# A change to a kernel

A Trainium2 kernel in Tile for eight cores. Each change is traced through the code before it is run; then its result is given, and at the end why.

## The inputs

From the reference program:

~~~python
D_MODEL = 2048
BATCH = 1
SEQ = 256
DEPTH = 2
HEAD_DIM = 128
GRID_W = 64
BLOCK = 128
EPS = 1e-6
NEG_INF = -1e30
NA_HEADS = 8
NA_WIN_R = 8
NA_WIN_C = 16
GQ_HEADS = 8
GKV_HEADS = 2
ROPE_BASE = 10000.0
DIL_GROUPS = ((128, 1), (512, 4), (2048, 16))
DIL_HEADS_PER_GROUP = 4
DIL_HEADS = 12
ALIBI_MAX_EXP = 8.0
WA = NA_HEADS * HEAD_DIM
WB_Q = GQ_HEADS * HEAD_DIM
WB_KV = GKV_HEADS * HEAD_DIM
WC = DIL_HEADS * HEAD_DIM
WC_OUT = DIL_HEADS_PER_GROUP * HEAD_DIM
SPLIT_SIZES = (WA, WA, WA, WB_Q, WB_KV, WB_KV, WC, WC, WC, WA, WB_Q, WC_OUT, 3 * D_MODEL)
N_IN = WA * 4 + WB_Q * 2 + WB_KV * 2 + WC * 3 + WC_OUT + 3 * D_MODEL
kernel_name = "hybrid_gated_parallel_encoder"
_drawn_inputs = setup_float32
def setup_float32(seed: int = 0) -> dict:
    key = jax.random.key(0)
    ks = jax.random.split(key, 12)
    f32 = jnp.float32
    return {
        "x": jax.random.normal(ks[0], (BATCH, SEQ, D_MODEL), f32),
        "pre_norm_g": 1.0 + 0.02 * jax.random.normal(ks[1], (DEPTH, D_MODEL), f32),
        "w_in": jax.random.normal(ks[2], (DEPTH, D_MODEL, N_IN), f32) * D_MODEL ** -0.5,
        "b_gate": 0.1 * jax.random.normal(ks[3], (DEPTH, 3 * D_MODEL), f32),
        "q_norm_g": 1.0 + 0.02 * jax.random.normal(ks[4], (DEPTH, HEAD_DIM), f32),
        "k_norm_g": 1.0 + 0.02 * jax.random.normal(ks[5], (DEPTH, HEAD_DIM), f32),
        "rpb": 0.1 * jax.random.normal(ks[6], (DEPTH, NA_HEADS, 2 * NA_WIN_R - 1, 2 * NA_WIN_C - 1), f32),
        "w_branch_a": jax.random.normal(ks[7], (DEPTH, WA, D_MODEL), f32) * WA ** -0.5,
        "w_branch_b": jax.random.normal(ks[8], (DEPTH, WB_Q, D_MODEL), f32) * WB_Q ** -0.5,
        "w_branch_c": jax.random.normal(ks[9], (DEPTH, WC_OUT, D_MODEL), f32) * WC_OUT ** -0.5,
        "w_out": jax.random.normal(ks[10], (DEPTH, D_MODEL, D_MODEL), f32) * D_MODEL ** -0.5,
        "post_norm_g": 1.0 + 0.02 * jax.random.normal(ks[11], (DEPTH, D_MODEL), f32),
    }
def setup_float32(seed=0):
    import zlib
    import numpy as np
    out = dict(_drawn_inputs(seed))
    spreads = {}
    factors = {'q_norm_g': 8.0, 'k_norm_g': 8.0}
    for name, (base, spread) in spreads.items():
        noise = np.random.default_rng([zlib.crc32(name.encode()), seed]).standard_normal(out[name].shape)
        drawn = base * np.exp(spread * noise) if base else spread * noise
        out[name] = __import__('jax').numpy.asarray(drawn.astype(out[name].dtype))
    for name, factor in factors.items():
        out[name] = (out[name] * factor).astype(out[name].dtype)
    return out
def setup_inputs():
    return {k: jnp.asarray(v).astype(jnp.bfloat16) for k, v in setup_float32(0).items()}
~~~

## The kernel

This version passes the check below. Parts that the changes do not touch are left out, as marked.

~~~python
import contextlib
import ml_dtypes
import numpy as np
import concourse.bass as bass
from concourse import mybir
BF = mybir.dt.bfloat16
F32 = mybir.dt.float32
F16 = mybir.dt.float16
ALU = mybir.AluOpType
ACTF = mybir.ActivationFunctionType
AX = mybir.AxisListType
RG = [list(range(8))]
D = 2048
EPS = 1e-6
SCALE = 128.0 ** -0.5
NEG = -1e30
# ... lines 17 to 26 left out
def _consts():
    cb = np.zeros((128, 512), np.float32)
# ... lines 29 to 39 left out
    cb[:, 256:512] = np.tile(np.where(ok, 0.0, NEG), (2, 4))
    cf = np.zeros((128, 1024), np.float32)
# ... lines 42 to 66 left out
def kernel(tc, ins, outs):
# ... lines 68 to 73 left out
    cb_d = nc.inline_tensor(cbn, name="k_cb")
    cf_d = nc.inline_tensor(cfn, name="k_cf")
    dt_d = nc.inline_tensor(dtn, name="k_dt")
    sl_d = nc.inline_tensor(sln, name="k_sl")
    pid = nc.partition_id()
    half = pid % 2
    sp = pid // 2
# ... lines 81 to 90 left out
    with contextlib.ExitStack() as es:
# ... lines 92 to 95 left out
        cpool = es.enter_context(tc.sbuf_pool(name="cpool", bufs=1))
        wpool = es.enter_context(tc.sbuf_pool(name="wpool", bufs=1))
        ring = es.enter_context(tc.sbuf_pool(name="ring", bufs=3))
        apool = es.enter_context(tc.sbuf_pool(name="apool", bufs=1))
        tpool = es.enter_context(tc.sbuf_pool(name="tpool", bufs=1))
        fpool = es.enter_context(tc.sbuf_pool(name="fpool", bufs=5))
        pp = es.enter_context(tc.psum_pool(name="pp", bufs=3))
        pa = es.enter_context(tc.psum_pool(name="pa", bufs=5))
        def mmt():
            return pp.tile([128, 512], F32, name="mm")
        def att(dt=F32):
            return pa.tile([128, 512 if dt == F32 else 1024], dt, name="at")
# ... lines 108 to 111 left out
        def open_block(outs_, n):
            box["st"] = contextlib.ExitStack()
            box["cc"] = box["st"].enter_context(
                tc.collective(replica_groups=RG, shared_outs=[t[:] for t in outs_], sems=n)
            )
            box["i"] = 0
        def exchange(dst, src, a2a=False, gate=False):
            cc = box["cc"]
            sem = cc.sems[box["i"]]
            box["i"] += 1
            kw = {"rearrange": PAT_A2A} if a2a else {"repeat": PAT_AG if len(src.shape) == 2 else "R p a f -> S p R a f"}
            inc = cc.remote_dma_broadcast_einops(dst, src, remote_sem=sem, **kw)
            g = nc.gpsimd.memset(gtile[:, 0:1], 0.0) if gate else None
            cc.wait_inc(sem, inc, acquire=[dst])
            return g
        wv_in = [w_in[l].rearrange("(k p) n -> p k n", p=128) for l in range(2)]
        def load_c(l, qs, gate=None):
# ... lines 129 to 139 left out
        def load_col(l, name, col, gate=None):
# ... lines 141 to 143 left out
        def load_5(l, gate=None):
            return load_col(l, "w5", (pid % 4) * 128 + quad * 4608 + 4096, gate)
        def load_k(l):
            t = wpool.tile([128, 4, 128], BF, name="wk")
            nc.sync.dma_start(out=t[:], in_=wv_in[l][:, bass.ds((pid % 4) * 4, 4), bass.ds(quad * 128 + 4096, 128)])
            return t
        def load_a(l, qs, gate=None):
            r = []
            col = sp * 1024 + (pid // 6) * 6144 + half * 512
            for q in qs:
                t = wpool.tile([128, 4, 512], BF, name=f"wa{q}")
                after(nc.sync.dma_start(out=t[:], in_=wv_in[l][:, 4 * q : 4 * q + 4, bass.ds(col, 512)]), gate)
                r.append(t)
            return r
        def load_g(l, b, gate=None):
            t = ring.tile([128, 16, 256], BF, name="w")
            after(
                nc.sync.dma_start(out=t[:], in_=wv_in[l][:, :, bass.ds(pid * 256 + 11776 + b * D, 256)]), gate
            )
            return t
        def load_b(l, gate=None):
            wab = ring.tile([128, 16, 256], BF, name="w")
            wbc = wpool.tile([128, 4, 256], BF, name="wbc")
            r = []
            for b in range(3):
                t = wbc[:, :, :] if b == 2 else wab[:, 8 * b : 8 * b + 8, :]
                after(nc.sync.dma_start(out=t, in_=wbr[b][l].rearrange("(k p) n -> p k n", p=128)), gate)
                r.append(t)
            return r
        def load_o(l, gate=None):
            t = ring.tile([128, 16, 256], BF, name="w")
            after(nc.sync.dma_start(out=t[:], in_=w_out[l].rearrange("(k p) n -> p k n", p=128)), gate)
            return t
        xn = apool.tile([128, 2, D], BF, name="xn")
        xv = ins["x"][0].rearrange("(h p) d -> p h d", p=128)
        cb = cpool.tile([128, 512], BF, name="cb")
        cf = cpool.tile([128, 1024], F32, name="cf")
# ... lines 181 to 190 stand in the diff
        nc.gpsimd.dma_start(out=rowsB[18:20, :], in_=ins["k_norm_g"][:, :])
        bgv = ins["b_gate"].rearrange("l (b n) -> (l b) n", b=3)
        for kk in range(2):
            nc.gpsimd.dma_start(
                out=rowsB[4 + 6 * kk : 10 + 6 * kk, :], in_=bgv[:, bass.ds(pid * 256 + kk * 128, 128)]
            )
        Wc = load_c(0, range(4))
        W5 = load_5(0)
# ... lines 199 to 204 stand in the diff
        one1 = cpool.tile([128, 1], BF, name="one1")
        nc.vector.memset(one1[:], 1.0)
        mhalf = cpool.tile([128, 4], F32, name="mhalf")
        nc.vector.memset(mhalf[:], -0.5)
# ... lines 209 to 236 stand in the diff
        ]
        for h in range(2):
            for q in range(4):
                for kk in range(4):
                    k = 4 * q + kk
                    nc.tensor.transpose(
                        tps[q][:, kk, h * 128 : h * 128 + 128], xn[:, h, k * 128 : k * 128 + 128], ident
                    )
            if h == 0:
                colp = att(BF)
# ... lines 247 to 253 stand in the diff
        psr0_ = att()
        for h in range(2):
            dg = tpool.tile([128, 128], F32, name=f"diag{h}")
            nc.vector.tensor_scalar(out=dg[:], in0=identf, scalar1=rs0[:, h : h + 1], scalar2=None, op0=ALU.mult)
# ... lines 258 to 263 stand in the diff
        for k in range(16):
# ... lines 265 to 287 stand in the diff
            cp2 = att(BF)
            nc.tensor.transpose(cp2[:, 0:32], rowsB[:, :], ident[0:32, 0:32])
            nc.vector.tensor_copy(out=cols[:, 32:64], in_=cp2[:, 0:32])
            nc.vector.tensor_scalar(out=bgh[:], in0=cols[:, 36:48], scalar1=0.5, scalar2=None, op0=ALU.mult)
        def setup_bias():
            for l in range(2):
                pj = att()
                nc.tensor.matmul(
                    pj[:], lhsT=cb[:, 128:256], rhs=skew[:, l, :, :].rearrange("p a f -> p (a f)"), start=True, stop=True
                )
                for hh in range(2):
                    nc.vector.scalar_tensor_tensor(
                        out=biasA[:, l, hh * 256 : hh * 256 + 256],
                        in0=pj[:, hh * 256 : hh * 256 + 256],
                        scalar=1.0 / SCALE,
                        in1=cb[:, 256:512],
                        op0=ALU.mult,
                        op1=ALU.add,
                    )
        def silu2(z, dst, tag):
            n = dst.shape[-1]
            th = tpool.tile([128, 256], F32, name="th" + tag)
            nc.scalar.activation(th[:, 0:n], z, ACTF.Tanh, scale=0.5)
            nc.vector.scalar_tensor_tensor(out=dst, in0=th[:, 0:n], scalar=1.0, in1=z, op0=ALU.add, op1=ALU.mult)
        def vnat(vts, name):
            n = len(vts)
            v = tpool.tile([128, n * 2, 128], F16, name=name)
            pv = att(F16)
            for g, vt in enumerate(vts):
                for kb in range(2):
                    o = (g * 2 + kb) * 128
                    nc.tensor.transpose(pv[:, o : o + 128], vt[:, kb * 128 : kb * 128 + 128], identh[:])
            nc.scalar.copy(out=v[:].rearrange("p a f -> p (a f)"), in_=pv[:, 0 : n * 256])
            return v
        def soft(S, nh, nkeys, vfn, zs, dst, scale, tag):
# ... lines 323 to 334 left out
            for h in range(nh):
                nc.scalar.activation(
# ... lines 337 to 339 left out
                    bias=nm[:, h : h + 1],
                    scale=SCALE if scale is None else scale[:, h : h + 1],
                    accum_out=sm[:, h : h + 1],
# ... lines 343 to 371 left out
            while zs not in ready:
                yield
            nc.vector.scalar_tensor_tensor(
                out=dst, in0=py[:, 0:w], scalar=0.25, in1=ready[zs][:], op0=ALU.mult, op1=ALU.mult
            )
        def proj(ps, w, src, start=True, stop=True, f0=0, fn=256):
            for k in range(16):
                nc.tensor.matmul(
                    ps, lhsT=w[:, k, :], rhs=src[:, k, :], start=(start and k == 0), stop=(stop and k == 15)
                )
                if k % 8 == 7:
                    yield
        ready = {}
        x1v = x0T[:].bitcast(F16)
        st = None
        for l in range(2):
            ready.clear()
            recC = apool.tile([128, 8, 256], F16, name="recC")
            all5 = apool.tile([128, 8, 256], F16, name="all5")
            recA = apool.tile([128, 8, 256], F16, name="recA")
            yA = apool.tile([128, 8, 256], F16, name="yA")
            yB = apool.tile([128, 8, 256], F16, name="yB")
            yC = apool.tile([128, 8, 128], F16, name="yC")
            mall = [apool.tile([128, 8, 2, 128], F16, name=f"mall{h}") for h in range(2)]
            dsts = [recC, all5, recA, yA, yB, yC] + mall
# ... lines 397 to 409 stand in the diff
                    nc.tensor.matmul(
                        psc[s // 2][:, (s % 2) * 256 : (s % 2) * 256 + 256],
                        lhsT=Wc[k // 4][:, k % 4, s * 128 : s * 128 + 128],
                        rhs=hT[:, k, :],
                        start=(k == 0 and s % 2 == 0),
                        stop=(k == 15 and s % 2 == 1),
                    )
            sendC = apool.tile([128, 8, 256], F16, name="sendC")
# ... lines 418 to 424 stand in the diff
                    )
            gC = exchange(recC[:], sendC[:], a2a=True, gate=(l == 1))
            if l == 1:
                Wz = load_col(1, "wz", sp * 128 + 11264, gC)
            ps5 = mmt()
            for _ in proj(ps5[:, 0:256], W5, hT):
                pass
            send5 = apool.tile([128, 256], F16, name="send5")
            nc.scalar.copy(out=send5[:], in_=ps5[:, 0:256])
            g5 = exchange(all5[:], send5[:], gate=True)
# ... lines 435 to 447 stand in the diff
            def units():
                nonlocal Wg, Wc, Wb
                psa = [mmt(), mmt()]
                for k in range(16):
                    for s in range(4):
                        nc.tensor.matmul(
                            psa[s // 2][:, (s % 2) * 256 : (s % 2) * 256 + 256],
                            lhsT=Wa[k // 4][:, k % 4, s * 128 : s * 128 + 128],
                            rhs=hT[:, k, :],
# ... lines 457 to 459 left out
                    if k % 2 == 1 and k < 15:
                        yield
                for s in range(2):
                    eng = nc.vector.tensor_copy if s == 0 else nc.scalar.copy
                    eng(out=sendA[:, bass.ds(half * 4 + 2 * s, 2), :], in_=psa[s][:].rearrange("p (a f) -> p a f", a=2))
                gA = exchange(recA[:], sendA[:], a2a=True, gate=(l == 1))
                if l == 1:
                    Wg += [load_g(1, 1, gA), load_g(1, 2, gA)]
                yield
                if l == 0:
                    psk = att()
                    for part in range(2):
                        hsrc = (hT, hlo)[part]
                        for k in range(4):
                            nc.tensor.matmul(
                                psk[:, 0:256],
                                lhsT=Wk[:, k, :],
                                rhs=hsrc[:, bass.ds((pid % 4) * 4 + k, 1), :].rearrange("p o f -> p (o f)"),
# ... lines 478 to 495 left out
                psz = mmt()
                for k in range(16):
                    nc.tensor.matmul(
                        psz[:, 0:128],
                        lhsT=Wz[:, k, :],
                        rhs=hT[:, k, bass.ds(half * 128, 128)],
# ... lines 502 to 504 left out
                szc = tpool.tile([128, 128], F32, name="szc")
                silu2(psz[:, 0:128], szc[:], "c")
                ready["c"] = szc
                yield
                psb = mmt()
                yield from proj(psb[:, 0:256], Wzb, hT)
                szb = tpool.tile([128, 256], F32, name="szb")
                silu2(psb[:, 0:256], szb[:], "b")
                ready["b"] = szb
                for b in range(3):
                    ps = mmt()
                    for k in range(16):
                        for s in range(2):
                            nc.tensor.matmul(
                                ps[:, s * 256 : s * 256 + 256],
                                lhsT=Wg[b][:, k, s * 128 : s * 128 + 128],
                                rhs=hT[:, k, :],
                                start=(k == 0 and s == 0),
                                stop=(k == 15 and s == 1),
                            )
                        if k % 4 == 3 and k < 15:
                            yield
# ... lines 527 to 533 stand in the diff
                    yield
            def chain_b():
                while "q" not in ready:
                    yield
                qb32 = ready["q"]
                sq = fpool.tile([128, 512], F32, name="f2k")
                qn = fpool.tile([128, 512], F32, name="f2k")
                qr = fpool.tile([128, 2, 256], F32, name="f2k")
                rq = tpool.tile([128, 4], F32, name="rq")
                rsc = tpool.tile([128, 2], F32, name="rsc")
                for s in range(2):
                    if s == 1:
                        while box["round"] < kround:
                            yield
                        src = tpool.tile([128, 256], F32, name="kb32")
                        flat = lambda i: kall[:, bass.ds(quad * 4 + i, 1), :].rearrange("p o f -> p (o f)")
                        if l == 0:
                            nc.vector.tensor_tensor(out=src[:], in0=flat(0), in1=flat(1), op=ALU.add)
                            nc.vector.tensor_tensor(out=src[:], in0=src[:], in1=flat(2), op=ALU.add)
                            nc.vector.tensor_tensor(out=src[:], in0=src[:], in1=flat(3), op=ALU.add)
                        else:
                            nc.vector.tensor_copy(
                                out=src[:], in_=all5[:, bass.ds(quad, 1), :].rearrange("p o f -> p (o f)")
                            )
                    else:
                        src = qb32
                    sl_ = slice(s * 256, s * 256 + 256)
                    nc.scalar.activation(sq[:, sl_], src[:], ACTF.Square)
                    nc.vector.tensor_scalar(
                        out=qn[:, sl_],
                        in0=src[:],
                        scalar1=cols[:, 48 + 2 * s + l : 49 + 2 * s + l],
# ... lines 566 to 586 left out
                    else:
                        nc.vector.tensor_tensor(out=sq[:, sl_], in0=sq[:, sl_], in1=qn[:, sl_], op=ALU.add)
                        dgs = []
                        for h in range(2):
                            dg = tpool.tile([128, 128], F32, name=f"diag{h}")
# ... lines 592 to 612 left out
                def vf():
                    vbT = tpool.tile([128, 256], F16, name="vbT")
                    nc.vector.tensor_copy(
                        out=vbT[:], in_=all5[:, bass.ds(quad + 2, 1), :].rearrange("p o f -> p (o f)")
                    )
                    return vnat([vbT[:]], "vb")
                ysb = apool.tile([128, 256], F16, name="ysb")
                yield from soft(pS[:].rearrange("p (h f) -> p h f", h=2), 2, 256, vf, "b", ysb[:], rsc, "b")
                box["gB"] = exchange(yB[:], ysb[:], gate=True)
            def chain_c():
                pS0, pS1 = att(), att()
                SC = tpool.tile([128, 1, 768], F32, name="SC")
                for g in range(3):
                    o = pS0[:, g * 256 : g * 256 + 256] if g < 2 else pS1[:, 0:256]
                    nc.tensor.matmul(
                        o, lhsT=recC[:, g, bass.ds(half * 128, 128)], rhs=recC[:, 3 + g, :], start=True, stop=True
                    )
                    nc.vector.scalar_tensor_tensor(
                        out=SC[:, 0, g * 256 : g * 256 + 256],
                        in0=dtab[:, g * 256 : g * 256 + 256],
                        scalar=slp[:, g : g + 1],
                        in1=o,
                        op0=ALU.mult,
                        op1=ALU.add,
                    )
                yield
                def vf():
                    vcT = tpool.tile([128, 256], F16, name="vcT")
                    nc.vector.tensor_copy(
                        out=vcT[:], in_=all5[:, bass.ds(sp + 4, 1), :].rearrange("p o f -> p (o f)")
                    )
                    return vnat([recC[:, 6, :], recC[:, 7, :], vcT[:]], "vc")
                ysc = apool.tile([128, 128], F16, name="ysc")
# ... lines 646 to 651 stand in the diff
                    in_=recA[:].rearrange("p (t u) f -> p t u f", u=2)[:, :, bass.ds(quad, 1), :].rearrange(
                        "p t o f -> p t (o f)"
                    ),
                )
                sza = tpool.tile([128, 256], F32, name="sza")
                ready["a"] = sza
                yield
                pS = att()
                for h in range(2):
                    nc.tensor.matmul(
                        pS[:, h * 256 : h * 256 + 256],
                        lhsT=hA[:, 0, h * 128 : h * 128 + 128],
                        rhs=hA[:, 1, :],
# ... lines 665 to 667 left out
                SA = fpool.tile([128, 512], F32, name="f2k")
                nc.vector.tensor_tensor(out=SA[:], in0=pS[:], in1=biasA[:, l, :], op=ALU.add)
                silu2(hA[:, 3, :], sza[:], "a")
                yield
                ysa = apool.tile([128, 256], F16, name="ysa")
                yield from soft(
# ... lines 674 to 676 left out
                    lambda: vnat([hA[:, 2, :]], "va"),
# ... lines 678 to 681 left out
                )
                exchange(yA[:], ysa[:])
            tg = apool.tile([128, 3, 2, 256], F32, name="tg")
            Wb = None
            fill = units()
            for _ in range(4 if l else 9):
# ... lines 688 to 694 stand in the diff
            rnd = 0
            done = False
            while live or starts or not done:
                box["round"] = rnd
                if rnd in starts:
# ... lines 700 to 707 left out
            if l == 1:
                x1n = apool.tile([128, 2, D], F16, name="hT")
                for h in range(2):
                    for q in range(4):
                        tp = pp.tile([128, 512], F16, name="mm")
                        for kk in range(4):
                            k = 4 * q + kk
                            nc.tensor.transpose(
                                tp[:, kk * 128 : kk * 128 + 128], x1v[:, k, h * 128 : h * 128 + 128], identh[:]
                            )
                        (nc.scalar.copy if q % 2 else nc.vector.tensor_copy)(
                            out=x1n[:, h, q * 512 : q * 512 + 512], in_=tp[:]
# ... lines 720 to 766 stand in the diff
                usends, sqss = [], []
                def stats(h):
                    pst = att()
                    for s in range(3):
                        for blk in range(2):
                            nc.tensor.matmul(
                                pst[:, s : s + 1],
                                lhsT=sqss[h][:, s, blk * 128 : blk * 128 + 128],
                                rhs=one1[:],
# ... lines 776 to 784 stand in the diff
                    for k in range(16):
                        for s in range(2):
                            nc.tensor.matmul(
                                po[:, s * 128 : s * 128 + 128],
                                lhsT=Wo[:, k, s * 128 : s * 128 + 128],
                                rhs=mall[h][:, k // 2, k % 2, :],
                                start=(k == 0 and s == 0),
                                stop=(k == 15 and s == 1),
                            )
                    usend = apool.tile([128, 2, 128], F16, name=f"usend{h}")
                    for s in range(2):
# ... lines 796 to 804 stand in the diff
                    nc.scalar.activation(sqs[:, 0, :], po[:, 0:256], ACTF.Square)
                    nc.vector.tensor_tensor(
                        out=sqs[:, 1, :].rearrange("p (a f) -> p a f", a=2),
                        in0=usend[:],
                        in1=x0T[:, bass.ds(pid * 2, 2), hs],
# ... lines 810 to 867 stand in the diff
                    po = mmt()
                    for k in range(16):
                        nc.tensor.matmul(
                            po[:, 0:256],
                            lhsT=mall[h][:, k // 2, k % 2, :],
                            rhs=Wo[:, k, :],
                            start=(k == 0),
# ... lines 875 to 881 stand in the diff
                    exchange(fall[h][:], fsend[:])
                box["st"].close()
                ov = out[0].rearrange("(h p) d -> p h d", p=128)
                for h in range(2):
                    r3 = tpool.tile([128, 1], F32, name=f"a1{h}")
                    nc.vector.tensor_reduce(
                        out=r3[:], in_=fall[h][:, :, 128:129].rearrange("p r f -> p f r"), axis=AX.X, op=ALU.add
                    )
                    rstd_of(r3[:], r3[:])
# ... lines 891 to 904 stand in the diff
~~~

## The check

Each version is built for the chip and then run in the instruction-level simulator with its race detector on. The run must end, and the outputs must be finite and agree with the reference within bounds. A version can fail by a data race, a semaphore race, a deadlock, NaN or inf, wrong values, a read of memory that it has not written, or a refusal by the build. The simulator fills memory that was never written with NaN and refuses most reads of bytes that still belong to an earlier tile. Tile gives a tile its slot at its first write; tiles of one tag take their slots in the order in which the code first writes them, while other ready work may be reordered; a deadlock over slots is found when the kernel is built.

## Change 1, to the kernel above

~~~diff
--- before.py
+++ after.py
@@ -181,10 +181,10 @@
         rowsA = cpool.tile([32, 128], BF, name="rowsA")
         rowsB = cpool.tile([32, 128], BF, name="rowsB")
         nc.sync.dma_start(out=xn[:, 0, :], in_=xv[:, 0, :])
+        nc.sync.dma_start(out=cb[:], in_=cb_d[:, :])
+        nc.sync.dma_start(out=xn[:, 1, :], in_=xv[:, 1, :])
         nc.sync.dma_start(out=rowsA[:], in_=ins["pre_norm_g"].rearrange("l (k p) -> (l k) p", p=128))
-        nc.scalar.dma_start(out=cb[:], in_=cb_d[:, :])
-        nc.scalar.dma_start(out=xn[:, 1, :], in_=xv[:, 1, :])
-        nc.scalar.dma_start(out=cf[:, 0:512], in_=cf_d[:, 0:512])
+        nc.sync.dma_start(out=cf[:, 0:512], in_=cf_d[:, 0:512])
         nc.vector.memset(rowsB[:], 0.0)
         nc.gpsimd.dma_start(out=rowsB[0:4, :], in_=ins["post_norm_g"].rearrange("l (k p) -> (l k) p", p=128))
         nc.gpsimd.dma_start(out=rowsB[16:18, :], in_=ins["q_norm_g"][:, :])
@@ -199,6 +199,23 @@
         Wa = load_a(0, range(4))
         Wk = load_k(0)
         Wq = load_col(0, "wq", pid * 128 + 3072)
+        nc.sync.dma_start(out=cf[:, 512:1024], in_=cf_d[:, 512:1024])
+        dtab = cpool.tile([128, 768], BF, name="dtab")
+        nc.sync.dma_start(out=dtab[:], in_=dt_d[bass.ds(half, 1), :, :].rearrange("o p f -> (o p) f"))
+        slp = cpool.tile([128, 4], F32, name="slp")
+        nc.sync.dma_start(out=slp[:], in_=sl_d[bass.ds(sp, 1), :, :].rearrange("o p f -> (o p) f"))
+        skew = tpool.tile([128, 2, 2, 256], BF, name="SC")
+        rt = ins["rpb"][:, :, :, :]
+        for l in range(2):
+            for hh in range(2):
+                for r2 in range(2):
+                    r = 2 * hh + r2
+                    src = bass.AP(rt.tensor, l * 465 + (7 - r) * 31 - 48, [[1, 64], [31, 4], [1, 64]])
+                    nc.sync.dma_start(
+                        out=skew[r2 * 64 : r2 * 64 + 64, l, hh, :].rearrange("p (a c) -> p a c", a=4), in_=src
+                    )
+        g2row = cpool.tile([128, 256], BF, name="g2row")
+        nc.sync.dma_start(out=g2row[:], in_=ins["post_norm_g"][1:2, :].to_broadcast([128, 256]))
         ident = cb[:, 0:128]
         identf = cf[:, 0:128]
         onesf = cf[:, 128:256]
@@ -209,28 +226,29 @@
         warm = cpool.tile([128, 1], F32, name="warm")
         nc.scalar.activation(warm[:], mhalf[:, 0:1], ACTF.Tanh)
         sendA = apool.tile([128, 8, 256], F16, name="sendA")
-        nc.vector.memset(sendA[:], 0.0)
+        nc.gpsimd.memset(sendA[:], 0.0)
         def rstd_of(dst, src):
             n = dst.shape[-1]
             nc.vector.tensor_scalar(out=dst, in0=src, scalar1=1.0 / D, scalar2=EPS, op0=ALU.mult, op1=ALU.add)
             nc.gpsimd.tensor_tensor(out=dst, in0=dst, in1=mhalf[:, 0:n], op=ALU.pow)
         junk = apool.tile([128, D], BF, name="mall0")
         junk2 = apool.tile([128, D], BF, name="mall1")
-        sxp = cpool.tile([128, 2], F32, name="sxp")
+        sxp = cpool.tile([128, 4], F32, name="sxp")
         sx = cpool.tile([128, 2], F32, name="sx")
-        nc.scalar.activation(junk[:], xn[:, 0, :], ACTF.Square, accum_out=sx[:, 0:1])
-        nc.scalar.activation(junk2[:, 0:1024], xn[:, 1, 0:1024], ACTF.Square, accum_out=sxp[:, 0:1])
+        for h, jk in enumerate((junk, junk2)):
+            nc.scalar.activation(
+                jk[:, 0:1024], xn[:, h, 0:1024], ACTF.Square, accum_out=sxp[:, h : h + 1]
+            )
+            nc.vector.scalar_tensor_tensor(
+                out=jk[:, 1024:2048],
+                in0=xn[:, h, 1024:2048],
+                scalar=1.0,
+                in1=xn[:, h, 1024:2048],
+                op0=ALU.mult,
+                op1=ALU.mult,
+                accum_out=sxp[:, 2 + h : 3 + h],
+            )
         identh = cpool.tile([128, 128], F16, name="identh")
-        nc.vector.tensor_copy(out=identh[:], in_=ident)
-        nc.vector.scalar_tensor_tensor(
-            out=junk2[:, 1024:2048],
-            in0=xn[:, 1, 1024:2048],
-            scalar=1.0,
-            in1=xn[:, 1, 1024:2048],
-            op0=ALU.mult,
-            op1=ALU.mult,
-            accum_out=sxp[:, 1:2],
-        )
         x0T = apool.tile([128, 16, 256], BF, name="x0T")
         tps = [
             pp.tile([128, 4, 256], BF, name="mm") if q < 2 else pa.tile([128, 4, 256], BF, name="at") for q in range(4)
@@ -247,7 +265,7 @@
                 nc.tensor.transpose(colp[:, 0:32], rowsA[:, :], ident[0:32, 0:32])
                 cols = cpool.tile([128, 64], F32, name="cols")
                 nc.vector.tensor_copy(out=cols[:, 0:32], in_=colp[:, 0:32])
-        nc.vector.tensor_tensor(out=sx[:, 1:2], in0=sxp[:, 0:1], in1=sxp[:, 1:2], op=ALU.add)
+        nc.vector.tensor_tensor(out=sx[:], in0=sxp[:, 0:2], in1=sxp[:, 2:4], op=ALU.add)
         rs0 = cpool.tile([128, 2], F32, name="rs0")
         rstd_of(rs0[:], sx[:])
         nc.scalar.copy(out=x0T[:, 0:4, :], in_=tps[0][:])
@@ -258,6 +276,7 @@
             nc.tensor.matmul(psr0_[:, h * 128 : h * 128 + 128], lhsT=onesf, rhs=dg[:], start=True, stop=True)
         rb0 = tpool.tile([128, 256], F32, name="rb0")
         nc.vector.tensor_copy(out=rb0[:], in_=psr0_[:, 0:256])
+        nc.vector.tensor_copy(out=identh[:], in_=ident)
         for q in range(1, 4):
             nc.scalar.copy(out=x0T[:, 4 * q : 4 * q + 4, :], in_=tps[q][:])
         hT = apool.tile([128, 16, 256], F16, name="hT")
@@ -265,23 +284,6 @@
             nc.vector.scalar_tensor_tensor(
                 out=hT[:, k, :], in0=x0T[:, k, :], scalar=cols[:, k : k + 1], in1=rb0[:], op0=ALU.mult, op1=ALU.mult
             )
-        nc.gpsimd.dma_start(out=cf[:, 512:1024], in_=cf_d[:, 512:1024])
-        dtab = cpool.tile([128, 768], BF, name="dtab")
-        nc.gpsimd.dma_start(out=dtab[:], in_=dt_d[bass.ds(half, 1), :, :].rearrange("o p f -> (o p) f"))
-        slp = cpool.tile([128, 4], F32, name="slp")
-        nc.gpsimd.dma_start(out=slp[:], in_=sl_d[bass.ds(sp, 1), :, :].rearrange("o p f -> (o p) f"))
-        skew = tpool.tile([128, 2, 2, 256], BF, name="SC")
-        rt = ins["rpb"][:, :, :, :]
-        for l in range(2):
-            for hh in range(2):
-                for r2 in range(2):
-                    r = 2 * hh + r2
-                    src = bass.AP(rt.tensor, l * 465 + (7 - r) * 31 - 48, [[1, 64], [31, 4], [1, 64]])
-                    nc.gpsimd.dma_start(
-                        out=skew[r2 * 64 : r2 * 64 + 64, l, hh, :].rearrange("p (a c) -> p a c", a=4), in_=src
-                    )
-        g2row = cpool.tile([128, 256], BF, name="g2row")
-        nc.gpsimd.dma_start(out=g2row[:], in_=ins["post_norm_g"][1:2, :].to_broadcast([128, 256]))
         bgh = cpool.tile([128, 12], F32, name="bgh")
         biasA = cpool.tile([128, 2, 512], F32, name="biasA")
         def setup_cols():
@@ -397,13 +399,25 @@
             if l == 0:
                 kall = apool.tile([128, 8, 256], F32, name="xn")
                 uT = [apool.tile([128, 8, 2, 128], F16, name=f"uT{h}") for h in range(2)]
-                sall = [cpool.tile([128, 8, 3], F32, name=f"sall{h}") for h in range(2)]
-                dsts += [kall] + uT + sall
-                open_block(dsts, 13)
+                sall = cpool.tile([128, 8, 6], F32, name="sall")
+                dsts += [kall, sall] + uT
+                open_block(dsts, 12)
             else:
                 fall = [apool.tile([128, 8, 129], F32, name=f"uT{h}") for h in range(2)]
                 dsts += fall
                 open_block(dsts, 10)
+            if l == 0:
+                hlo = ring.tile([128, 16, 256], F16, name="w")
+                prev = None
+                for k in range(17):
+                    if k < 16:
+                        h32 = fpool.tile([128, 256], F32, name="f2k")
+                        nc.vector.scalar_tensor_tensor(
+                            out=h32[:], in0=x0T[:, k, :], scalar=cols[:, k : k + 1], in1=rb0[:], op0=ALU.mult, op1=ALU.mult
+                        )
+                    if prev is not None:
+                        nc.vector.tensor_tensor(out=hlo[:, k - 1, :], in0=prev[:], in1=hT[:, k - 1, :], op=ALU.subtract)
+                    prev = h32
             psc = [mmt(), mmt()]
             for k in range(16):
                 for s in range(4):
@@ -418,7 +432,7 @@
             for s in range(2):
                 for s2 in range(2):
                     p_ = 2 * s + s2
-                    eng = nc.vector.tensor_copy if s == 0 else nc.scalar.copy
+                    eng = nc.vector.tensor_copy if s == 0 and l == 1 else nc.scalar.copy
                     eng(
                         out=sendC[:, 2 * p_ : 2 * p_ + 2, :],
                         in_=psc[s][:, s2 * 256 : s2 * 256 + 256].unsqueeze(1).to_broadcast([128, 2, 256]),
@@ -435,13 +449,6 @@
             if l == 0:
                 Wzb = load_col(0, "wzb", pid * 128 + 10240, g5)
                 Wz = load_col(0, "wz", sp * 128 + 11264, g5)
-                hlo = ring.tile([128, 16, 256], F16, name="w")
-                for k in range(16):
-                    h32 = fpool.tile([128, 256], F32, name="f2k")
-                    nc.vector.scalar_tensor_tensor(
-                        out=h32[:], in0=x0T[:, k, :], scalar=cols[:, k : k + 1], in1=rb0[:], op0=ALU.mult, op1=ALU.mult
-                    )
-                    nc.vector.tensor_tensor(out=hlo[:, k, :], in0=h32[:], in1=hT[:, k, :], op=ALU.subtract)
                 Wg = []
             else:
                 Wg = [load_g(1, 0, g5)]
@@ -527,7 +534,7 @@
                     for s in range(2):
                         c = s * 6 + l * 3 + b
                         nc.scalar.activation(
-                            tg[:, b, s, :], ps[:, s * 256 : s * 256 + 256], ACTF.Tanh, bias=bgh[:, c : c + 1], scale=0.5
+                            tg[:, (0, 2, 1)[b], s, :], ps[:, s * 256 : s * 256 + 256], ACTF.Tanh, bias=bgh[:, c : c + 1], scale=0.5
                         )
                     if b == 0:
                         Wb = load_b(l)
@@ -646,6 +653,9 @@
                 yield from soft(SC[:], 1, 768, vf, "c", ysc[:], None, "c")
                 exchange(yC[:], ysc[:])
             def chain_a():
+                if l == 0:
+                    setup_bias()
+                    yield
                 hA = tpool.tile([128, 4, 256], F16, name="hA")
                 nc.vector.tensor_copy(
                     out=hA[:],
@@ -688,7 +698,6 @@
                 next(fill)
             if l == 0:
                 setup_cols()
-                setup_bias()
             starts = {0: chain_c, 5 if l == 0 else 9: chain_a, 4 if l == 0 else 7: chain_b}
             kround = 9 if l == 0 else 7
             live = []
@@ -720,47 +729,55 @@
                         )
             for h in range(2):
                 hs = slice(h * 128, h * 128 + 128)
-                pc, pab = mmt(), mmt()
-                for k in range(4):
-                    for s in range(2):
+                pac, pb = mmt(), mmt()
+                for s in range(2):
+                    for k in range(4):
                         nc.tensor.matmul(
-                            pc[:, s * 128 : s * 128 + 128],
+                            pac[:, (2 + s) * 128 : (3 + s) * 128],
                             lhsT=Wb[2][:, k, s * 128 : s * 128 + 128],
                             rhs=yC[:, 2 * k + h, :],
                             start=(k == 0 and s == 0),
-                            stop=(k == 3 and s == 1),
-                        )
-                for b in range(2):
-                    for k in range(8):
-                        for s in range(2):
-                            nc.tensor.matmul(
-                                pab[:, (2 * b + s) * 128 : (2 * b + s) * 128 + 128],
-                                lhsT=Wb[b][:, k, s * 128 : s * 128 + 128],
-                                rhs=(yA, yB)[b][:, k, hs],
-                                start=(b == 0 and k == 0 and s == 0),
-                                stop=(b == 1 and k == 7 and s == 1),
-                            )
-                mc = fpool.tile([128, 2, 128], F32, name="f2k")
+                            stop=False,
+                        )
+                for k in range(8):
+                    for s in range(2):
+                        nc.tensor.matmul(
+                            pac[:, s * 128 : s * 128 + 128],
+                            lhsT=Wb[0][:, k, s * 128 : s * 128 + 128],
+                            rhs=yA[:, k, hs],
+                            start=False,
+                            stop=(k == 7 and s == 1),
+                        )
+                for k in range(8):
+                    for s in range(2):
+                        nc.tensor.matmul(
+                            pb[:, s * 128 : s * 128 + 128],
+                            lhsT=Wb[1][:, k, s * 128 : s * 128 + 128],
+                            rhs=yB[:, k, hs],
+                            start=(k == 0 and s == 0),
+                            stop=(k == 7 and s == 1),
+                        )
+                mac = fpool.tile([128, 2, 2, 128], F32, name="f2k")
                 nc.vector.scalar_tensor_tensor(
-                    out=mc[:],
+                    out=mac[:],
+                    in0=tg[:, 0:2, :, hs],
+                    scalar=1.0,
+                    in1=pac[:].rearrange("p (b s f) -> p b s f", b=2, s=2),
+                    op0=ALU.add,
+                    op1=ALU.mult,
+                )
+                nc.vector.tensor_tensor(out=mac[:, 0], in0=mac[:, 0], in1=mac[:, 1], op=ALU.add)
+                mb = fpool.tile([128, 2, 128], F32, name="f2k")
+                nc.vector.scalar_tensor_tensor(
+                    out=mb[:],
                     in0=tg[:, 2, :, hs],
                     scalar=1.0,
-                    in1=pc[:, 0:256].rearrange("p (s f) -> p s f", s=2),
+                    in1=pb[:, 0:256].rearrange("p (s f) -> p s f", s=2),
                     op0=ALU.add,
                     op1=ALU.mult,
                 )
-                mab = fpool.tile([128, 2, 2, 128], F32, name="f2k")
-                nc.vector.scalar_tensor_tensor(
-                    out=mab[:],
-                    in0=tg[:, 0:2, :, hs],
-                    scalar=1.0,
-                    in1=pab[:].rearrange("p (b s f) -> p b s f", b=2, s=2),
-                    op0=ALU.add,
-                    op1=ALU.mult,
-                )
-                nc.vector.tensor_tensor(out=mc[:], in0=mc[:], in1=mab[:, 0], op=ALU.add)
                 msend = apool.tile([128, 2, 128], F16, name=f"msend{h}")
-                nc.vector.tensor_tensor(out=msend[:], in0=mc[:], in1=mab[:, 1], op=ALU.add)
+                nc.vector.tensor_tensor(out=msend[:], in0=mb[:], in1=mac[:, 0], op=ALU.add)
                 gm = exchange(mall[h][:], msend[:], gate=(h == 1 and l == 0))
             if l == 0:
                 Wc = Wc + load_c(1, range(2, 4), gm)
@@ -776,9 +793,8 @@
                                 start=(blk == 0),
                                 stop=(blk == 1),
                             )
-                    ssend = cpool.tile([128, 3], F32, name=f"ssend{h}")
-                    nc.vector.tensor_copy(out=ssend[:], in_=pst[:, 0:3])
-                    return exchange(sall[h][:], ssend[:], gate=(h == 1))
+                    nc.vector.tensor_copy(out=ssend[:].rearrange("p (s h) -> p s h", h=2)[:, :, h], in_=pst[:, 0:3])
+                ssend = cpool.tile([128, 6], F32, name="ssend")
                 for h in range(2):
                     hs = slice(h * 128, h * 128 + 128)
                     po = mmt()
@@ -796,9 +812,9 @@
                         nc.scalar.activation(
                             usend[:, s, :], po[:, s * 128 : s * 128 + 128], ACTF.Copy, scale=cols[:, 32 + s : 33 + s]
                         )
+                    exchange(uT[h][:], usend[:])
                     if h == 1:
                         stats(0)
-                    exchange(uT[h][:], usend[:])
                     sqs = tpool.tile([128, 3, 256], BF, name=("Pc", "PTc")[h])
                     sqss.append(sqs)
                     us = usend[:].rearrange("p a f -> p (a f)")
@@ -810,58 +826,73 @@
                         op=ALU.mult,
                     )
                     nc.vector.tensor_tensor(out=sqs[:, 2, :], in0=us, in1=us, op=ALU.mult)
-                gs = stats(1)
+                stats(1)
+                gs = exchange(sall[:], ssend[:], gate=True)
                 W5 = load_5(1, gs)
                 Wa = load_a(1, range(4), gs)
                 Wq = load_col(1, "wq", pid * 128 + 3072, gs)
                 Wzb = load_col(1, "wzb", pid * 128 + 10240, gs)
                 box["st"].close()
                 hT = apool.tile([128, 16, 256], F16, name="hT")
-                for h in range(2):
-                    hs = slice(h * 128, h * 128 + 128)
-                    st = tpool.tile([128, 4], F32, name=f"st{h}")
-                    r2 = tpool.tile([128, 2], F32, name=f"r2{h}")
-                    a1 = tpool.tile([128, 1], F32, name=f"a1{h}")
-                    nc.vector.tensor_reduce(
-                        out=st[:, 0:3], in_=sall[h][:, :, 0:3].rearrange("p r f -> p f r"), axis=AX.X, op=ALU.add
-                    )
-                    rstd_of(r2[:, 0:1], st[:, 0:1])
-                    nc.vector.tensor_tensor(out=a1[:], in0=st[:, 2:3], in1=r2[:, 0:1], op=ALU.mult)
-                    nc.vector.scalar_tensor_tensor(
-                        out=a1[:], in0=st[:, 1:2], scalar=2.0, in1=a1[:], op0=ALU.mult, op1=ALU.add
-                    )
-                    nc.vector.scalar_tensor_tensor(
-                        out=a1[:], in0=a1[:], scalar=r2[:, 0:1], in1=sx[:, h : h + 1], op0=ALU.mult, op1=ALU.add
-                    )
-                    rstd_of(r2[:, 1:2], a1[:])
-                    rbs = tpool.tile([128, 2, 128], F16, name=f"rbs{h}")
+                st = tpool.tile([128, 6], F32, name="st")
+                r2 = tpool.tile([128, 2], F32, name="r2")
+                rs1 = tpool.tile([128, 2], F32, name="rs1")
+                nc.vector.tensor_reduce(out=st[:], in_=sall[:].rearrange("p r f -> p f r"), axis=AX.X, op=ALU.add)
+                rstd_of(r2[:], st[:, 0:2])
+                rbs = tpool.tile([128, 2, 256], F16, name="rbs")
+                def bcast(v, j):
+                    ps = att()
+                    for h in range(2):
+                        dg = tpool.tile([128, 128], F32, name=f"diag{h}")
+                        nc.vector.tensor_scalar(
+                            out=dg[:], in0=identf, scalar1=v[:, h : h + 1], scalar2=None, op0=ALU.mult
+                        )
+                        nc.tensor.matmul(ps[:, h * 128 : h * 128 + 128], lhsT=onesf, rhs=dg[:], start=True, stop=True)
+                    nc.scalar.copy(out=rbs[:, j, :], in_=ps[:, 0:256])
+                bcast(r2, 0)
+                nc.vector.tensor_tensor(out=rs1[:], in0=st[:, 4:6], in1=r2[:], op=ALU.mult)
+                nc.vector.scalar_tensor_tensor(
+                    out=rs1[:], in0=st[:, 2:4], scalar=2.0, in1=rs1[:], op0=ALU.mult, op1=ALU.add
+                )
+                nc.vector.tensor_tensor(out=rs1[:], in0=rs1[:], in1=r2[:], op=ALU.mult)
+                nc.vector.tensor_tensor(out=rs1[:], in0=rs1[:], in1=sx[:], op=ALU.add)
+                rstd_of(rs1[:], rs1[:])
+                def x1_of(c):
+                    tmp = tpool.tile([128, 2, 256], F16, name=("Pa", "PTa")[c % 2])
+                    for h in range(2):
+                        hs = slice(h * 128, h * 128 + 128)
+                        nc.vector.tensor_tensor(
+                            out=tmp[:, :, hs],
+                            in0=uT[h][:, c],
+                            in1=rbs[:, 0:1, hs].to_broadcast([128, 2, 128]),
+                            op=ALU.mult,
+                        )
+                    nc.vector.tensor_tensor(
+                        out=x1v[:, 2 * c : 2 * c + 2, :], in0=tmp[:], in1=x0T[:, 2 * c : 2 * c + 2, :], op=ALU.add
+                    )
+                def h1_of(c):
+                    tm2 = tpool.tile([128, 2, 256], F16, name=("Pb", "PTb")[c % 2])
+                    nc.vector.tensor_tensor(
+                        out=tm2[:],
+                        in0=x1v[:, 2 * c : 2 * c + 2, :],
+                        in1=rbs[:, 1:2, :].to_broadcast([128, 2, 256]),
+                        op=ALU.mult,
+                    )
                     for j in range(2):
-                        dg = tpool.tile([128, 128], F32, name=f"diag{j}")
-                        nc.vector.tensor_scalar(
-                            out=dg[:], in0=identf, scalar1=r2[:, j : j + 1], scalar2=None, op0=ALU.mult
-                        )
-                        ps = att()
-                        nc.tensor.matmul(ps[:, 0:128], lhsT=onesf, rhs=dg[:], start=True, stop=True)
-                        nc.scalar.copy(out=rbs[:, j, :], in_=ps[:, 0:128])
-                    uv = uT[h][:].rearrange("p r a f -> p (r a) f")
-                    for c in range(4):
-                        ks = slice(4 * c, 4 * c + 4)
-                        tmp = tpool.tile([128, 4, 128], F16, name=("Pa", "PTa")[c % 2])
-                        nc.vector.tensor_tensor(
-                            out=tmp[:], in0=uv[:, ks, :], in1=rbs[:, 0:1, :].to_broadcast([128, 4, 128]), op=ALU.mult
-                        )
-                        nc.vector.tensor_tensor(
-                            out=x1v[:, ks, hs], in0=tmp[:], in1=x0T[:, ks, hs], op=ALU.add
-                        )
-                        tm2 = tpool.tile([128, 4, 128], F16, name=("Pb", "PTb")[c % 2])
-                        nc.vector.tensor_tensor(
-                            out=tm2[:], in0=x1v[:, ks, hs], in1=rbs[:, 1:2, :].to_broadcast([128, 4, 128]), op=ALU.mult
-                        )
-                        for j in range(4):
-                            k = 4 * c + j
-                            nc.scalar.activation(
-                                hT[:, k, hs], tm2[:, j, :], ACTF.Copy, scale=cols[:, 16 + k : 17 + k]
+                        k = 2 * c + j
+                        if c == 0:
+                            nc.vector.tensor_scalar(
+                                out=hT[:, k, :], in0=tm2[:, j, :], scalar1=cols[:, 16 + k : 17 + k], scalar2=None, op0=ALU.mult
                             )
+                        else:
+                            nc.scalar.activation(hT[:, k, :], tm2[:, j, :], ACTF.Copy, scale=cols[:, 16 + k : 17 + k])
+                x1_of(0)
+                bcast(rs1, 1)
+                x1_of(1)
+                for c in range(8):
+                    h1_of(c)
+                    if c < 6:
+                        x1_of(c + 2)
             else:
                 for h in range(2):
                     fsend = apool.tile([128, 129], F32, name=f"fsend{h}")
@@ -875,7 +906,7 @@
                             stop=(k == 15),
                         )
                     nc.vector.tensor_tensor(
-                        out=fsend[:].bitcast(F16)[:, 0:256], in0=po[:, 0:256], in1=g2row[:], op=ALU.mult
+                        out=fsend[:, 0:128].bitcast(F16), in0=po[:, 0:256], in1=g2row[:], op=ALU.mult
                     )
                     fj = tpool.tile([128, 256], BF, name=("va", "vb")[h])
                     nc.scalar.activation(fj[:], po[:, 0:256], ACTF.Square, accum_out=fsend[:, 128:129])
@@ -891,14 +922,18 @@
                     fv = fall[h][:].bitcast(F16)
                     for c in range(2):
                         yo = fpool.tile([128, 4, 256], BF, name="f2k")
-                        nc.vector.scalar_tensor_tensor(
+                        yt = fpool.tile([128, 4, 256], F16, name="f2k")
+                        fc = fv[:, 4 * c : 4 * c + 4, 0:256]
+                        if c == 0:
+                            nc.vector.tensor_scalar(out=yt[:], in0=fc, scalar1=r3[:], scalar2=None, op0=ALU.mult)
+                        else:
+                            nc.scalar.activation(yt[:], fc, ACTF.Copy, scale=r3[:])
+                        nc.vector.tensor_tensor(
                             out=yo[:],
-                            in0=fv[:, 4 * c : 4 * c + 4, 0:256],
-                            scalar=r3[:],
+                            in0=yt[:],
                             in1=x1n[:, h, c * 1024 : c * 1024 + 1024].rearrange("p (a f) -> p a f", a=4),
-                            op0=ALU.mult,
-                            op1=ALU.add,
-                        )
-                        (nc.sync if c == 0 else nc.scalar).dma_start(
+                            op=ALU.add,
+                        )
+                        nc.sync.dma_start(
                             out=ov[:, h, c * 1024 : c * 1024 + 1024], in_=yo[:].rearrange("p a f -> p (a f)")
                         )
~~~

### Trace

1. Hunks in order.
- Start-up loads: `cb`, `xn[:, 1, :]`, `rowsA`, `cf[:, 0:512]` move to sync. `cf` second half, `dtab`, `slp`, `skew` (tpool, name "SC") and `g2row` move from gpsimd to sync, and earlier.
- `sendA` memset moves to gpsimd; `sxp` grows to 4 columns; both squares are split over ScalarE and VectorE; the `identh` copy moves later.
- `sall` becomes one `[128, 8, 6]` tile; `open_block` takes 12 instead of 13.
- The `hlo` loop moves before `psc` and is skewed by one.
- `sendC` copies at l == 0 all go to ScalarE.
- `tg` is permuted by `(0, 2, 1)[b]`.
- `setup_bias()` moves out of the prologue into `chain_a`.
- Mix: `pac`, `pb`, `mac`, `mb` replace `pc`, `pab`, `mc`, `mab`.
- Stats: one `ssend`, one exchange.
- Layer-0 tail: `st`, `r2`, `rs1`, `rbs`, `bcast`, `x1_of`, `h1_of`.
- Final output: `fsend` slice, new `yt`, stores on sync.

2. Sync loads. Do any need a cast, which HWDGE cannot do? `cb` and the first half of `cf` were already HWDGE loads from the same inline tensors. `g2row`, `skew` and `rowsA` are BF from bf16 inputs. `dtab` (BF) and `slp` (F32) come from `dtn` and `sln`, whose dtypes are in left-out lines, so those two remain open. For `skew`, the lowest offset is l=0, r=3: 4·31−48 = 76, and the highest start is 465+217−48 = 634 with reach 63+93+63 = 219, so 853. This stays inside each head-strided tensor.

3. RMS sums. h=0 writes `sxp[:, 0:1]` and `sxp[:, 2:3]`; h=1 writes columns 1 and 3. `in0=sxp[:, 0:2], in1=sxp[:, 2:4]` therefore pairs each h correctly. `identh` is written before `vnat` uses it, and `bgh` and `cols` 32..63 still come from `setup_cols()` before the rounds.

4. `hlo` loop. k=0: `h32`0 is written, `prev` is None. k=1: `h32`1 is written, then `hlo[:, 0]` = `h32`0 − `hT`0. k=8: `hlo[:, 7]`. k=16: no new tile, and `prev` is `h32`15, giving `hlo[:, 15]`. Two live tiles fit in `bufs=5`. `hlo` is still the first printed layer-0 tile of the ring tag.

5. Semaphores. Layer 0 previously had C, 5, A, k, yA, yB, yC, two `mall`, two `uT`, two `sall` = 13, counting k as one exchange in left-out lines. One `sall` exchange gives 12, matching `open_block(dsts, 12)`. Layer 1 keeps 10.

6. `skew` against SC: who reads the slot, and when? `tpool` has `bufs=1`, and `skew = tpool.tile([128, 2, 2, 256], BF, name="SC")` shares a slot with `SC = tpool.tile([128, 1, 768], F32, name="SC")` in `chain_c`. The early DMAs write `skew` first. Its last reader is the matmul in `setup_bias`, `rhs=skew[:, l, :, :]`, for l = 0 and 1.
Before the change, `setup_bias()` was called ahead of `starts`, so `skew` was finished before SC. Now `starts = {0: chain_c, 5 ...: chain_a}` puts SC's first write in round 0 and the reads of `skew` in round 5. So SC's `scalar_tensor_tensor` on VectorE must wait for matmuls that the code issues five rounds later.

7. Could those matmuls simply be scheduled ahead as other ready work? Their inputs `cb` and `skew` are ready early. Their output, though, is `pj = att()`, tag "at" in `pa` with 5 slots, and tiles of one tag are first written in code order. So `pj` cannot go before any earlier "at" tile.
Round 0: `pS0, pS1 = att(), att()`. Their matmuls need only `recC`, so they are written; but they are released only after the SC writes that read them, so two slots stay held.
Rounds 1 to 4: `yield from soft(SC[:], 1, 768, ...)`. `soft` exponentiates S with `bias=nm`, transposes the probabilities and accumulates `py`. The `vnat` tile `pv = att(F16)` does not depend on SC. Any probability transpose tile and `py` do. If one of these in "at" is created before round 5, the cycle is: SC write → release of `skew` → `setup_bias` matmul → first write of `pj` → first write of that tile → exp of SC → SC write.

8. Is such a tile created before round 5? The lines of `soft` that allocate and yield (323 to 334, 343 to 371) are left out, so the round cannot be counted exactly. With `nh` = 1 there is one activation, six 128-column transposes and a small product, and five advances separate the start of `chain_c` from the start of `chain_a`. Five advances without reaching the first transposed tile would be slow for one head. A longer `soft` would let `pj` in early and avoid the cycle. The likely outcome is a slot cycle found while building.

9. Mix. `pac`: the first matmul (s=0, k=0, columns 256:384) has start and clears the bank bits; columns 384:512 and 0:256 then overwrite on first touch and add afterwards. The zero-region rule on the Trainium skill's PSUM page supports this, since all of it is one bank and all 128 partitions. `tg` slots are A, C, B; `tg[:, 0:2]` pairs with columns A then C, and `tg[:, 2]` with `pb`. `mac` is 2 KiB, the size of "f2k". One PSUM input per instruction is legal.

10. Stats. `ssend` viewed `(s h)` places column 2s+h. `stats(0)` fills h=0, `stats(1)` h=1, both before the exchange. `st[:, 0:2]`, `2:4`, `4:6` are the three statistics for both halves, and `rs1` repeats the old formula.

11. Tail. `x1_of(c)` overwrites `x1v` rows 2c and 2c+1 in place of the same `x0T` rows, at equal element size. `bcast(rs1, 1)` precedes `h1_of(0)`. The loop forms x1 for c+2 up to 7 at c = 5; `h1_of(7)` follows `x1_of(7)`. The two `bcast` matmuls per tile are closed groups, so the second start loses no partial sum.

12. Final output. `yt` is 2 KiB in "f2k"; `fsend[:, 0:128].bitcast(F16)` is 256 wide, the same bytes as before. `r3` is a `[128, 1]` scale.

13. Weighing. Arithmetic, flags, exchange counts and layouts close. The SC slot is the one place where a later reader of the old tile sits behind the new tile's first write. The forecast is a deadlock over tpool "SC" and the "at" slots, reported at build; what remains uncertain is the hidden yield pattern of `soft`.

Verdict before the run: it deadlocks (chance of passing: 14 in 100).

### Result

The version deadlocked.

~~~text
concourse.bass_interp.DeadlockException: Deadlock detected!
Tile SC_535 (needed by I-537, InstTensorScalarPtr from kernel.py::637) is waiting for a slot of tag 'SC' (without tag= or offset=, a tile's tag is its name) of pool 'tpool' (bufs=1); all of that tag's slots are held by SC_171.
Tile w_606 (needed by I-607, InstDMACopy from kernel.py::161) is waiting for a slot of tag 'w' (without tag= or offset=, a tile's tag is its name) of pool 'ring' (bufs=3); all of that tag's slots are held by w_292, w_525, w_527.
If the tiles on a line above must be live at the same time, raise bufs= for their tag or give some of them another tag.
Core 0, ins I-538, InstMatmult from kernel.py::634 deadlocked waiting for instruction I-537, InstTensorScalarPtr from kernel.py::637 to complete in instruction I-538
Core 0, ins I-539, InstTensorScalarPtr from kernel.py::637 deadlocked waiting for instruction I-538, InstMatmult from kernel.py::634 to complete in instruction I-539
Core 0, ins I-539, InstTensorScalarPtr from kernel.py::637 deadlocked waiting for instruction I-537, InstTensorScalarPtr from kernel.py::637 to start in instruction I-539
Core 0, ins I-540, InstMatmult from kernel.py::634 deadlocked waiting for instruction I-538, InstMatmult from kernel.py::634 to start in instruction I-540
Core 0, ins I-541, InstTensorScalarPtr from kernel.py::637 deadlocked waiting for instruction I-540, InstMatmult from kernel.py::634 to complete in instruction I-541
Core 0, ins I-541, InstTensorScalarPtr from kernel.py::637 deadlocked waiting for instruction I-539, InstTensorScalarPtr from kernel.py::637 to start in instruction I-541
Core 0, ins I-543, InstMatmult from kernel.py::381 deadlocked waiting for instruction I-540, InstMatmult from kernel.py::634 to start in instruction I-543
Core 0, ins I-544, InstMatmult from kernel.py::381 deadlocked waiting for instruction I-543, InstMatmult from kernel.py::381 to start in instruction I-544
[cut]
~~~

## Trying a fix

Step 6 found the fault. SC_535 at line 637 is `chain_c`'s score tile, SC_171 is `skew`, and moving `setup_bias()` into `chain_a` put its reader behind. Line 634 is `chain_c`'s matmul. The repair is a slot whose next owner follows that reader: "hA", also 2 KiB.

~~~diff
--- before.py
+++ after.py
@@ -205,5 +205,5 @@
         slp = cpool.tile([128, 4], F32, name="slp")
         nc.sync.dma_start(out=slp[:], in_=sl_d[bass.ds(sp, 1), :, :].rearrange("o p f -> (o p) f"))
-        skew = tpool.tile([128, 2, 2, 256], BF, name="SC")
+        skew = tpool.tile([128, 2, 2, 256], BF, name="hA")
         rt = ins["rpb"][:, :, :, :]
         for l in range(2):
~~~

`hA` is first written directly after `setup_bias()` in `chain_a`, so the wait points backwards, and 2·2·256·2 equals 4·256·2 bytes, adding no space. The ring line for w_606 is likely a consequence: line 381 is `proj`, held behind I-540, and a hidden call probably reads `hlo`. The remaining risks are a second ring cycle, the two `pj` tiles among the five "at" slots, and a fault elsewhere in this large change. A pass is more likely than not. Chance of passing: 85 in 100.

The patched version passed the check.

The run confirms that giving `skew` the "hA" slot removes the deadlock, and the ring wait on w_606 goes with no edit to `ring`, so it was a consequence; that a hidden `proj` call reads `hlo` stays a guess. The patch cures the fault for the check, and the patched version was not run on a chip. It keeps the late `setup_bias()` and gives up no part of the change; its hunks were not tested alone.

## Why change 1 failed

The rule comes from the message: `tpool` has `bufs=1`, so a second tile of a tag gets its slot only when the first is released. In the passing kernel the call of `setup_bias()` in the prologue, ahead of `starts`, protected the slot.

The block stands earlier than step 8 puts it. I-537 is the first write of the new `SC`. I-538, the second matmul into `pS0`, waits for I-537 to complete; I-540, the matmul into `pS1`, waits for I-538 to start; the `proj` matmul I-543 waits for I-540. The printed part does not name the `setup_bias` matmul. It is likely stuck behind these: it comes later in the code, and its `pj` follows `pS1` in tag "at", whose tiles are first written in code order.

In the patched version the reader of `skew` precedes the next owner of its slot in the code, so the wait points backwards.

On a chip. The build stops while the instructions are being ordered, so no program exists and nothing reaches a chip.

The trace in hindsight. Step 6 decided it, with the right tiles and order of use. Step 1 is false in counting `rowsA` among the loads that "move to sync": its `nc.sync.dma_start` line is unchanged, and only its place in the order differs; nothing in the verdict rests on it. Step 7 is false in "Their matmuls need only `recC`, so they are written": I-538 waits for I-537 and I-540 for I-538, so at most the first of the three can have run. For the same reason "two slots stay held" is false: `pS1` has had no first write and holds no slot. Step 8 is false in "A longer `soft` would let `pj` in early and avoid the cycle": `pS1`, ahead of `pj` in tag "at", is not yet written, so the stop comes before `soft` and its length is irrelevant. Step 13 is false in "the "at" slots": I-540, the first write of `pS1`, waits for I-538 to start, not for a slot of "at". Step 8 rested on left-out lines and a guess. The patched version keeps the `dtab` and `slp` loads and passes, which settles the doubt of step 2 for the check.

To carry over. When a call that reads a tile is moved later, check whether a later tile of the same tag that needs its slot (with `bufs=1`, the next one) is now first written before that read, and whether the read stands behind work that waits for that write.
